# A change to a kernel

A Trainium2 kernel in Tile. Each change is traced through the code before it is run; then its result is given, and at the end why.

## The inputs

From the reference program:

~~~python
D_MODEL = 1024
BATCH = 1
SEQ = 256
DEPTH = 4
N_MIXERS = 3
HEAD_DIM = 64
PLE_DIM = 256
D_FF = 4 * D_MODEL
NORM_EPS = 1e-6
NEG_INF = -1e30
Q_BLOCK = 128
REL_BUCKETS = 32
REL_MAX_DIST = 128
REL_HEADS = D_MODEL // HEAD_DIM
DA_HEADS = D_MODEL // (2 * HEAD_DIM)
DA_IN = 3 * D_MODEL
NSA_HEADS = D_MODEL // HEAD_DIM
NSA_KV_GROUPS = 4
NSA_GROUP_SIZE = NSA_HEADS // NSA_KV_GROUPS
NSA_CMP_LEN = 32
NSA_CMP_STRIDE = 16
NSA_CMP_HIDDEN = 256
NSA_SEL_LEN = 64
NSA_TOP_N = 16
NSA_WINDOW = 512
NSA_Q_CHUNK = 64
NSA_FORCE_SCORE = 1e4
NSA_KV_DIM = NSA_KV_GROUPS * HEAD_DIM
NSA_IN = NSA_HEADS * HEAD_DIM + 6 * NSA_KV_DIM + 3 * NSA_HEADS
FOX_HEADS = D_MODEL // HEAD_DIM
FOX_IN = 3 * D_MODEL + FOX_HEADS
N_DA = (DEPTH + 2) // 3
N_NSA = (DEPTH + 1) // 3
N_FOX = DEPTH // 3
DEPTH_2 = 2
A_WIDTH = D_MODEL // 2
A_HEADS = A_WIDTH // HEAD_DIM
DILATED_BRANCHES = ((128, 1), (512, 4), (2048, 16))
BLOCK = 128
B_WIDTH = D_MODEL // 2
B_GROUPS = 4
CHUNK = 128
CONV_WIDTH = 31
def setup_inputs(seed=0):
    out = dict(first_inputs(seed))
    for name, value in second_inputs(seed + 1).items():
        if name != "x":
            out[name + "_2"] = value
    return out
def setup_inputs(seed=0):
    import zlib
    import numpy as np
    out = dict(_drawn_inputs(seed))
    spreads = {}
    factors = {'da_subln': 2.967,
     'rel_bias_2': 8.0,
     'norm1_g_2': 4.989,
     'norm2_g_2': 4.582,
     'b_ada_2': 5.853,
     'ev_gmlp_ln_g_2': 8.0,
     'ev_gmlp_ln_b_2': 8.0,
     'ev_b_s_2': 8.0,
     'od_b_dw_2': 30.737,
     'od_conv_ln_g_2': 8.0,
     'od_conv_ln_b_2': 39.389,
     'moe_b_group_2': 8.0,
     'moe_b_router_2': 8.0}
    for name, (base, spread) in spreads.items():
        noise = np.random.default_rng([zlib.crc32(name.encode()), seed]).standard_normal(out[name].shape)
        drawn = base * np.exp(spread * noise) if base else spread * noise
        out[name] = __import__('jax').numpy.asarray(drawn.astype(out[name].dtype))
    for name, factor in factors.items():
        out[name] = (out[name] * factor).astype(out[name].dtype)
    return out
~~~

## The kernel

This version passes the check below. Parts that the changes do not touch are left out, as marked.

~~~python
import math
from contextlib import ExitStack, contextmanager
from itertools import cycle, repeat
import numpy as np
import concourse.bass as bass
import concourse.tile as tile
from concourse import mybir
from concourse._compat import with_exitstack
F32 = mybir.dt.float32
F32R = mybir.dt.float32r
BF16 = mybir.dt.bfloat16
I32 = mybir.dt.int32
# ... lines 13 to 32 left out
class Net:
# ... lines 34 to 91 left out
    def pipeline(self, items, stages, us):
        state = [None] * len(items)
        for t in range(len(items) + len(stages) - 1):
            todo = [(t - k, f) for k, f in enumerate(stages) if f is not None and 0 <= t - k < len(items)]
            for i, f in todo:
                state[i] = f(items[i], state[i])
                self.fill(us / len(todo))
# ... lines 99 to 376 left out
        return self.toeplitz("T1", 4 * c)
    def toeplitz(self, name, h0):
        t = self.tm([128, 4, 256])
        M = self.tables[name, h0 // 4]
        self.nc.sync.dma_start(t, bass.AP(tensor=M.tensor, offset=M.offset + 127,
                                          ap=[[384, 128], [128 * 385, 4], [1, 256]]))
        return t
    def proj_a(self, xT, w, c0, scale=1.0, perm=False, ntile=4, outs=None):
        u = w if outs else self.unit(w, c0, perm=perm)
        res = []
        for b in range(0, ntile, 2):
            p = self.pB([128, 2, S])
            for j in range(2):
                yield from self.mm_a(p[:, j], xT, u, b + j)
            t = outs[b // 2] if outs else self.one([128, 2, S], "qk", bufs=self.bq)
            self.nc.scalar.mul(t, p, scale)
            res.append(t)
        return res
    def proj_2(self, xT, w, c0, scale=1.0):
        u = [self.piece(w[:, c0:c0 + 256])]
        p = self.pB([128, 2, S])
        for j in range(2):
            yield from self.mm_a(p[:, j], xT, u, j)
        t = self.one([128, 2, S], "qk", bufs=self.bq)
        self.nc.scalar.mul(t, p, scale)
        return t
    def out_proj(self, oT, get, h, parts=(0, 1), y=None):
        first = y is None
        y = y or self.wide()
        for i, k in enumerate(parts):
            for u in range(2):
                yield from self.mm_b(y[u], oT, [get(k, u)], h, start=first and i == 0, stop=not first or i == 1)
        return y
    def values(self, xT, w, c0, n=D, later=False, early=None):
        uv = [early or self.begin_unit(w, c0)] + [self.unit(w, c0 + c) for c in range(512, n, 512)]
        V = [self.one([128, n], "val", bufs=2) for _ in range(2)]
        def part(h, u):
            p = self.pB([128, 512])
            yield from self.mm_b(p, xT, uv[u], h)
            self.nc.scalar.copy(V[h][:, HALVES[u]], p)
        for u in range(len(uv)):
            self.now(part(0, u))
        yield
        for u in range(len(uv) - later):
            self.now(part(1, u))
        return (V, part(1, len(uv) - 1)) if later else V
    def diff_attention(self, xT, oT, half, ia, lam_init):
        nc, v, a = self.nc, self.nc.vector, self.a
        w = a["da_w_in"][ia]
        V, rest = yield from self.values(xT, w, 2048, later=True)
        lq = self.a2([128, 4, 64])
        self.bcast(a["da_lambda"][ia].rearrange("a b -> (a b)"), 256, lq.rearrange("p a b -> p (a b)"))
        e = self.small([128, 2], "lame")
        for c in range(2):
            jk = self.a2([128, 64])
            v.scalar_tensor_tensor(jk, lq[:, 2 * c], 1.0, lq[:, 2 * c + 1], op0=OP.mult, op1=OP.mult,
                                   accum_out=e[:, c:c + 1])
        nc.scalar.activation(e, e, AF.Exp)
        nlam = self.one([128, 1], "nlam")
        v.tensor_sub(nlam, e[:, 1:2], e[:, 0:1])
        v.tensor_scalar(nlam, nlam, -lam_init, None, op0=OP.add)
        sg = self.one([128, 128], "subln")
        self.bcast(a["da_subln"][ia], 128, sg)
        v.tensor_scalar(sg, sg, 1.0 - lam_init, None, op0=OP.mult)
        q, k, T, O, sums = {}, {}, {}, {}, {}
        def load(c):
            if c < 4 and c not in q:
                q[c] = self.spawn(self.proj_2(xT, w, c * 256, -0.125))
                k[c] = self.spawn(self.proj_2(xT, w, 1024 + c * 256))
                if ia:
                    T[c] = self.toeplitz("T1", 4 * c)
                else:
                    T[c] = self.spawn(self.chunk(c))
        rows = lambda c: slice(c * 64, c * 64 + 64)
        def numerators(item, _):
            b, h, grp, then = item
            c = 2 * b + grp[0] // 2
            q_, k_ = self.finish(q[c]), self.finish(k[c])
            if isinstance(T[c], Task):
                T[c] = self.finish(T[c])
# ... lines 457 to 464 stand in the diff
                lambda i, e: k_[rows(e), i % 2],
                lambda i, e: T[c][:, 2 * (i % 2) + e, (1 - h) * 128:])
            for t in (q[then], k[then]):
                self.finish(t)
            return res
# ... lines 470 to 475 stand in the diff
            rl, f = self.small([128, n, 2], "drl"), self.small([128, n], "df")
            v.reciprocal(rl, l)
            self.tick(1)
            v.scalar_tensor_tensor(f, rl[:, :, 1], nlam, l[:, :, 0], op0=OP.mult, op1=OP.mult)
            v.tensor_copy(sums[b, h][:, grp[0]:grp[0] + n], rl[:, :, 0])
            self.tick(1)
            for i in range(n):
                v.scalar_tensor_tensor(s[:, i, 0], s[:, i, 1], f[:, i:i + 1], s[:, i, 0], op0=OP.mult, op1=OP.add)
            pt = self.pB([128, n * nk, 128])
            for i in range(n):
                for kt in range(nk):
                    nc.tensor.transpose(pt[:, i * nk + kt], s[:, i, 0, kt * 128:(kt + 1) * 128], self.ident)
            self.clock += 0.22
            aT = self.one([128, 2, 128], "aT", bufs=3)
            nc.scalar.copy(aT, pt)
            return aT
        def weighed(item, aT):
            b, h, grp, _ = item
            if b:
                self.finish(rest)
            if grp[0] == 0:
                O[b, h] = self.pB([128, 4, 128])
            o = O[b, h]
            nk = h + 1
            for i, hd in enumerate(grp):
                cs = slice((4 * b + hd) * 128, (4 * b + hd + 1) * 128)
                for kt in range(nk):
                    nc.tensor.matmul(o[:, hd], aT[:, i * nk + kt], V[kt][:, cs], start=kt == 0, stop=kt == nk - 1)
            self.clock += 0.43
            if grp[-1] != 3:
                return None
            ss = self.small([128, 4], "dss")
            for hd in range(4):
                jk = self.one([128, 128], "djk", BF16)
                nc.scalar.activation(jk, o[:, hd], AF.Square, accum_out=ss[:, hd:hd + 1])
            on = self.a2([128, 512])
            return on, self.aside(normed(o, on, ss, sums[b, h]))
        def normed(o, on, ss, rl0):
            v.tensor_tensor(ss, ss, rl0, OP.mult)
            yield
            v.tensor_tensor(ss, ss, rl0, OP.mult)
            yield
            r = yield from self.rsq_steps(ss, 1.0 / 128, 4)
            v.tensor_tensor(r, r, rl0, OP.mult)
            yield
            for hd in range(4):
                self.weighted = v.scalar_tensor_tensor(on[:, hd * 128:(hd + 1) * 128], o[:, hd], r[:, hd:hd + 1], sg,
                                                       op0=OP.mult, op1=OP.mult)
                yield
        def out(item, state):
            b, h, _, _ = item
            if state is not None:
                on, chain = state
                self.settle(chain)
                if b == h == 1:
                    self.fill(4)
                self.transpose_in(on, oT, h, 512, 4 * b)
                if b == 1:
                    half(h)
                elif h:
# ... lines 536 to 542 stand in the diff
        sc = [self.pB([128, n, kn]) for _ in range(2)]
        for j, i in enumerate(grp):
            for e in range(2):
                nc.tensor.matmul(sc[e][:, j], q(i, e), k(i, e)[:, :kn], start=True, stop=True)
        self.clock += 0.86
        s = self.a2([128, n, 2, kn])
        m = self.small([128, n, 2], "am")
        l = self.small([128, n, 2], "al")
        for j, i in enumerate(grp):
            for e in range(2):
                v.tensor_tensor_reduce(s[:, j, e], sc[e][:, j], table(i, e), 1.0, 3e38, OP.add, OP.min,
                                       m[:, j, e:e + 1])
                self.tick()
                nc.scalar.activation(s[:, j, e], s[:, j, e], AF.Exp, bias=m[:, j, e:e + 1], scale=-1.0,
                                     accum_out=l[:, j, e:e + 1])
        return s, l
    def turned(self, h, grp, s):
        nc = self.nc
        nk = h + 1
        pt = self.pB([128, 4, 128])
        for b in range(4):
            j, e, kt = b // (2 * nk), b // nk % 2, b % nk
            nc.tensor.transpose(pt[:, b], s[:, j, e, kt * 128:(kt + 1) * 128], self.ident)
        pT = self.a2([128, 4, 128])
        nc.scalar.copy(pT, pt)
        self.clock += 0.44
        return pT
    def weigh(self, h, grp, pT, v_, o):
        nk = h + 1
        for j, i in enumerate(grp):
            for kt in range(nk):
                for e in range(2):
                    self.nc.tensor.matmul(o(i, e), v_(i, e, kt), pT[:, (2 * j + e) * nk + kt],
                                          start=kt == 0, stop=kt == nk - 1)
        self.clock += 0.44
    def attention(self, blocks, load, v_, oT, half, us, rest=None):
        rows = lambda e: slice(64 * e, 64 * e + 64)
        O, loaded = {}, {0: load(0)}
        rest = rest and self.spawn(rest)
        def numerators(item, _):
            b, h, grp, then = item
            c = 2 * b + grp[0] // 2
            q, k, table = loaded[c]
            q_, k_ = self.finish(q), self.finish(k)
            if c + 1 < 2 * blocks and c + 1 not in loaded:
                loaded[c + 1] = load(c + 1)
            if c == 3 and h == 0:
                half(-2)
            res = self.scores(
                h, grp,
                lambda m, e: q_[rows(e), m % 2, h * 128:(h + 1) * 128],
                lambda m, e: k_[rows(e), m % 2],
                lambda m, e: table(h, m % 2, e))
            for t in loaded[then][:2]:
                self.finish(t)
            return res
        def transposed(item, state):
            s, l = state
            v = self.nc.vector
            v.reciprocal(l, l)
            self.weighted = v.tensor_tensor(s, s, l[:, :, :, None].to_broadcast(s.shape), OP.mult)
            return self.turned(item[1], item[2], s)
        def weighed(item, pT):
            b, h, grp, _ = item
            if b and rest:
                self.finish(rest)
            if grp[0] == 0:
                O[b, h] = self.pB([128, 4, 128])
            self.weigh(h, grp, pT, lambda m, e, kt: v_(b, m, e, kt), lambda m, e: O[b, h][rows(e), m])
            if grp[-1] == 3:
                self.into(oT, h, 4 * b, O[b, h])
                return True
        def out(item, done):
            b, h, _, _ = item
            if done:
                if b == blocks - 1:
                    half(h)
                elif h:
                    half(-1)
        self.pipeline(self.quads(blocks), [numerators, transposed, weighed, out], us)
    @staticmethod
    def quads(blocks):
        items = []
        for b in range(blocks):
            first = [(b, 0, (0, 1)), (b, 1, (0,))]
            if b < blocks - 1:
                items += first + [(b, 1, (1,)), (b, 0, (2, 3))]
            else:
                items += first + [(b, 0, (2, 3)), (b, 1, (1,))]
            items += [(b, 1, (2,)), (b, 1, (3,))]
        of = [2 * b + g[0] // 2 for b, _, g in items]
        return [i + (t,) for i, t in zip(items, of[1:] + of[-1:])]
# ... lines 635 to 702 left out
    def nsa_attention(self, xT, oT, half):
# ... lines 704 to 804 left out
        def numerators(item, _):
            gp, h, br, grp = item
# ... lines 807 to 809 left out
            return self.scores(
                h, grp,
# ... lines 812 to 814 left out
        def transposed(item, state):
            gp, h, br, grp = item
# ... lines 817 to 824 left out
            for j, r in enumerate(grp):
# ... lines 826 to 829 left out
            return self.turned(h, grp, s)
        def weighed(item, pT):
            gp, h, br, grp = item
            if br == 0 and grp[0] == 0:
# ... lines 834 to 843 left out
            for j, r in enumerate(grp):
# ... lines 845 to 851 left out
        def out(item, _):
            gp, h, br, _ = item
            if gp == 1 and br == 2:
                half(h)
            elif br == 2 and h == 0:
                half(-2)
# ... lines 858 to 860 left out
        self.pipeline(items, [numerators, transposed, weighed, out], 1.4)
    def fox_attention(self, xT, oT, half):
# ... lines 863 to 891 left out
        self.attention(2, load, lambda b, m, e, kt: V[kt][:, (8 * b + 2 * m + e) * 64:(8 * b + 2 * m + e + 1) * 64],
                       oT, half, 4.0, rest)
# ... lines 894 to 1035 left out
    def even_mixer(self, xT, oT, half):
# ... lines 1037 to 1048 left out
        def part(h):
            done[h] = done.get(h, 0) + 1
            if done[h] == 2:
                half(h)
# ... lines 1053 to 1097 left out
    def odd_mixer(self, xT, oT, half):
# ... lines 1099 to 1215 left out
        def weighed(*ms):
# ... lines 1217 to 1227 left out
        for f, ms, us in ((scores, (0,), 0), (scores, (1,), 0), (keep, (0, 1), 3), (scores, (2,), 3),
                          (between, (0, 1), 2), (scores, (3,), 0), (weighed, (0, 1), 1), (keep, (2, 3), 3),
                          (between, (2, 3), 4), (weighed, (2, 3), 0)):
# ... lines 1231 to 1235 left out
        half(-3)
# ... lines 1237 to 1260 left out
        for h in range(2):
            self.transpose_in(y[h], oT, h, 512, 0, 0.5)
            half(h)
# ... lines 1264 to 1314 left out
        R.ones, R.before = [], []
        before = self.t2([128, 128])
        nc.gpsimd.memset(before, 1.0)
        nc.gpsimd.affine_select(before, before, pattern=[[1, 128]], compare_op=OP.is_gt, fill=0.0, base=0,
                                channel_multiplier=-1)
# ... lines 1320 to 1793 left out
    def mixed(self, mix, oT, w, order=(0, 1)):
# ... lines 1795 to 1805 left out
        def half(h):
            if h == -3:
                tasks[0] = tasks[1] = self.spawn(together())
            elif h < 0:
                tasks[h % 2] = self.spawn(self.out_proj(oT, get, h % 2, order[:1]))
            elif h == 0:
                if 0 in tasks:
                    y = self.finish(tasks[0])
                    if 1 in tasks and tasks[1] is tasks[0]:
                        y = y[0]
                    tasks[0] = self.spawn(self.out_proj(oT, get, 0, order[1:], y))
                else:
                    tasks[0] = self.spawn(self.out_proj(oT, get, 0, order))
        self.half, self.ahead = half, lambda k: [get(k, u) for u in range(2)]
# ... lines 1820 to 1826 left out
        return (self.finish(tasks[0]), begin,
                lambda y, u: self.now(self.mm_b(y[u], oT, [get(order[1], u)], 1, start=False)))
    def first_layer(self, i, mix, oT, w_out, after):
        nc, v = self.nc, self.nc.vector
        ng = self.a["norm_g"][i]
        xg, r2 = {}, {}
        y, begin, end = self.mixed(mix, oT, w_out)
        raws = [self.load(self.a["mlp_w1"][i, k * 512:(k + 1) * 512, :512]) for k in range(2)]
        mT = self.xT_new()
        if i == 3:
            self.pools = ExitStack()
            self.rt = self.pools.enter_context(self.tc.tile_pool(name="rt", bufs=1, reuse_waits="tile"))
        with self.phase(f"mlp{i}", 4, 4):
            g1, g2 = self.bcast(ng[1]), self.bcast(ng[2])
            gg = self.tm()
            with self.behind(self.weighted):
                v.tensor_tensor(gg, g1, g2, OP.mult)
                for h in range(2):
                    xg[h] = self.tm()
                    for n in HALVES:
                        v.tensor_tensor(xg[h][:, n], self.x[h][:, n], g2[:, n], OP.mult)
            def enter(y, h):
                r = self.rstd(y)
                for n, yn in zip(HALVES, y):
                    t = self.t2([128, 512])
                    v.scalar_tensor_tensor(t, yn, r, gg[:, n], op0=OP.mult, op1=OP.mult)
                    v.tensor_add(xg[h][:, n], xg[h][:, n], t)
                return r
            def update(y, h, r):
                for n, yn in zip(HALVES, y):
                    v.scalar_tensor_tensor(yn, yn, r, g1[:, n], op0=OP.mult, op1=OP.mult)
                    v.tensor_add(self.x[h][:, n], self.x[h][:, n], yn)
                r = self.rstd([self.x[h]])
                r2[h] = self.one([128, 1], f"r2{h}")
                v.tensor_tensor(r2[h], r, r, OP.mult)
            r0 = enter(y, 0)
            y1 = begin()
            for u in range(2):
                end(y1, u)
            pc = self.piece(self.a["ple_w"][i])
            u1 = [self.high(raw, 4 * k) for k, raw in enumerate(raws)]
            with self.behind(self.weighted):
                for u, raw in zip(u1, raws):
                    self.low(u, raw)
            self.transpose_in(xg[0], mT, 0)
            pT = self.ple_in(i)
            r1 = enter(y1, 1)
            self.ple_proj(pc, pT)
            last = self.transpose_in(xg[1], mT, 1)
            with self.behind(*last):
                update(y, 0, r0)
                update(y1, 1, r1)
            g3 = self.bcast(ng[3])
            Y, last = self.mlp(i, mT, u1)
            if i == 3:
                self.router_loads()
            xT = self.xT_new()
            y = [self.wide(), self.wide()]
            self.post_norm(Y[0], g3, 0, r2[0])
            with self.behind(*last):
                ug = [self.unit_apart(self.a["ple_gate_w"][i], 0)]
            for h in range(2):
                last = self.transpose_in(self.x[h], xT, h)
                if h == 0:
                    with self.behind(*last):
                        ug.append(self.unit(self.a["ple_gate_w"][i], 512))
                    self.post_norm(Y[1], g3, 1, r2[1])
                for u in range(2):
                    self.now(self.mm_b(y[h][u], xT, ug[u], h))
        after(lambda h: self.gated(y[h], h, i == 3))
    def store(self, h):
        self.nc.sync.dma_start(self.out[0, h * 128:(h + 1) * 128, :], self.x[h])
    def run(self, stop=None, start=0):
        a = self.a
        self.constants()
        self.leak, self.tables = 0.2, {}
        self.step(self.spawn(self.bias_table(a["rel_bias"], a["bucket_1"], 16, "T1")))
        self.spawn(self.ada_setup())
        li = lambda i: 0.8 - 0.6 * math.exp(-0.3 * i)
        done = lambda h: self.half(h)
# ... lines 1907 to 1916 stand in the diff
        def mixer(n, hT, oT):
            make, _, bufs, lows = layers[n]
            with self.phase(f"mix{n}", *bufs):
                self.lows = cycle(lows)
                yield from make(hT, oT)
                self.lows = repeat(self.nc.vector)
        state = {}
        def enter(n, update=None):
            if n == 5:
                hT, x1 = update
            else:
                hT = self.xT_new()
            oT = self.xT_new()
            if n == 4:
                self.routing = [self.router(l, *loaded) for l, loaded in enumerate(self.loaded)]
            if n < 4:
                g = self.bcast(a["norm_g"][n, 0])
                pre = lambda h: self.normed(g, h)
            else:
                if n == 4:
                    G, sh = self.mod_row(0, 1), self.mod_row(0, 0)
                    pre = lambda h: self.modulated(G, sh, h)
                else:
                    mix = mixer(n, hT, oT)
                    next(mix)
                    self.whole(self.modulated_in(hT, 1, x1))
                    return mix, oT
            mix, self.begin_unit = mixer(n, hT, oT), self.unit_apart if n == 4 else self.unit
            for h in range(2):
                if update:
                    update(h)
                if h:
                    x1, _ = pre(h)
                else:
                    xn, last = pre(h)
                    done = last
                    self.transpose_in(xn, hT, 0)
            with self.behind(done):
                next(mix)
            self.hold = self.transpose_in(x1, hT, 1)
            return mix, oT
        def after(n):
            def f(update):
                if n == stop:
                    for h in range(2):
                        update(h)
                        self.store(h)
                else:
                    state["mix"] = enter(n + 1, update)
            return f
        state["mix"] = enter(start)
        for n in range(start, 6):
            mix, oT = state["mix"]
            if n < 4:
                self.first_layer(n, mix, oT, layers[n][1], after(n))
            else:
                self.second_layer(n - 4, mix, oT, after(n))
            if stop == n:
                return
@with_exitstack
def net_kernel(ctx, tc, a, out, stop=None, start=0):
    Net(ctx, tc, a, out).run(stop, start)
def _bucket_onehot(max_dist):
    d = 255 - np.arange(256)
    big = 16 + (np.log(np.maximum(d, 1) / 16.0) / math.log(max_dist / 16) * 16).astype(np.int32)
    b = np.where(d < 16, d, np.minimum(big, 31))
    return (np.arange(32)[:, None] == b[None, :]).astype(np.float32)
def layout(inputs):
    arrays = {k: np.ascontiguousarray(v) for k, v in inputs.items()}
    arrays["bucket_1"] = _bucket_onehot(128)
    arrays["bucket_2"] = _bucket_onehot(2048)
    d = 255 - np.arange(256)
    n = (d <= 128).astype(np.int32) + (d % 4 == 0) + (d % 16 == 0)
    lc = np.where(n > 0, -np.log(np.maximum(n, 1)), BIG).astype(np.float32)
    arrays["branches"] = np.ascontiguousarray(np.broadcast_to(lc, (8, 256)))
    arrays["giota16"] = np.ascontiguousarray(np.broadcast_to(np.array(GROUPS)[np.arange(16) // 4], (128, 16)).astype(np.float32))
    arrays["iota16"] = np.ascontiguousarray(np.broadcast_to(np.arange(16, dtype=np.float32), (128, 16)))
    row, col = np.arange(60)[:, None], np.arange(128)[None, :]
    same = (row % 15) == (col % 16)
    arrays["nsa_sel"] = np.stack(
# ... lines 1997 to 2011 left out
~~~

## The check

Each version is built for the chip and then run in the instruction-level simulator with its race detector on. The run must end, and the outputs must be finite and agree with the reference within bounds. A version can fail by a data race, a semaphore race, a deadlock, NaN or inf, wrong values, a read of memory that it has not written, or a refusal by the build. The simulator fills memory that was never written with NaN and refuses most reads of bytes that still belong to an earlier tile. Tile gives a tile its slot at its first write; tiles of one tag take their slots in the order in which the code first writes them, while other ready work may be reordered; a deadlock over slots is found when the kernel is built.

## Change 1, to the kernel above

~~~diff
--- before.py
+++ after.py
@@ -457,8 +457,6 @@
             load(c + 1)
             if c == h == 0 and grp[0] == 0:
                 self.fill(1.5)
-            if c == 3 and h == 0:
-                half(-2)
             res = self.scores(
                 h, grp,
                 lambda i, e: q_[rows(e), i % 2, h * 128:(h + 1) * 128],
@@ -470,6 +468,8 @@
         def transposed(item, state):
             b, h, grp, _ = item
             s, l = state
+            if b and h == 0 and grp[0] == 2:
+                half(-2)
             n, nk = len(grp), h + 1
             if grp[0] == 0:
                 sums[b, h] = self.small([128, 4], "rl0")
@@ -536,7 +536,7 @@
                     half(-1)
         load(0)
         rest = self.spawn(rest)
-        self.pipeline(self.quads(2), [numerators, transposed, weighed, None, out], 2.2)
+        self.pipeline(self.quads(2), [numerators, None, transposed, weighed, None, out], 2.2)
     def scores(self, h, grp, q, k, table):
         nc, v = self.nc, self.nc.vector
         kn, n = 128 * (h + 1), len(grp)
@@ -1907,10 +1907,10 @@
         da = lambda ia, i: (lambda hT, oT: self.diff_attention(hT, oT, done, ia, li(i)))
         vector = self.nc.vector
         layers = [
-            (da(0, 0), a["da_w_out"][0], (0, 0, 5, 8), (vector,)),
+            (da(0, 0), a["da_w_out"][0], (0, 0, 6, 8), (vector,)),
             (lambda hT, oT: self.nsa_attention(hT, oT, done), a["nsa_w_out"][0], (0, 3, 5, 4), (vector,)),
             (lambda hT, oT: self.fox_attention(hT, oT, done), a["fox_w_out"][0], (0, 3, 6, 7), (vector,)),
-            (da(1, 3), a["da_w_out"][1], (0, 0, 5, 8), (vector,)),
+            (da(1, 3), a["da_w_out"][1], (0, 0, 6, 8), (vector,)),
             (lambda hT, oT: self.even_mixer(hT, oT, done), None, (0, 4, 6, 4), (vector,)),
             (lambda hT, oT: self.odd_mixer(hT, oT, done), None, (0, 10, 1, 4), (vector,)),
         ]
~~~

### Trace

1. The hunks in order.
 - `numerators`: loses `if c == 3 and h == 0: half(-2)`.
 - `transposed`: gains `if b and h == 0 and grp[0] == 2: half(-2)` after unpacking `s, l`. It touches `tasks[0]`, `oT` and a `wide()` result.
 - `pipeline`: the stage list becomes `[numerators, None, transposed, weighed, None, out]`.
 - `layers`: the tuples of both `da` layers go from `(0, 0, 5, 8)` to `(0, 0, 6, 8)`.

2. Item list of `quads(2)` as (b, h, grp): 0=(0,0,01), 1=(0,1,0), 2=(0,1,1), 3=(0,0,23), 4=(0,1,2), 5=(0,1,3), 6=(1,0,01), 7=(1,1,0), 8=(1,0,23), 9=(1,1,1), 10=(1,1,2), 11=(1,1,3). `numerators` runs item i at tick i. `transposed` moves from i+1 to i+2, `weighed` from i+2 to i+3, `out` from i+4 to i+5. The filter `f is not None` leaves `state[i]` alone in an empty stage, so `(s, l)` reaches `transposed` intact. The range has 17 ticks, and `out(11)` falls on t=16, the last.

3. Does `half(-2)` read `oT` too early? It spawns `out_proj(oT, get, 0, order[:1])`, which reads the b=0 half for h=0. `transpose_in(on, oT, h, 512, 4 * b)` writes that in `out(3)`, at t=8. The new condition holds for item 8 only, at t=10. Before the change these were t=7 and t=8. Leaving the call in `numerators(8)` at t=8 would have put it ahead of `out(3)` in the same tick; the move avoids exactly this.

4. The other calls: `out(5)` at t=10 reaches `half(-1)`, after `transposed(8)` in the same tick because todo runs in stage order. `out(8)` at t=13 calls `half(0)`, which finds `tasks[0]` and finishes it before passing `y`. The partial sum starts with part `order[0]` and continues with `start=False`, in the same order as before. `half(1)` has no branch in the printed `half`.

5. Are the `a2` slots enough? At the allocation in `numerators(8)`, s6 and s7 have not been transposed, and `on` of item 3 is pending (`weighed` t=6, `out` t=8). With s8 that is 4 tiles. At t=8 `weighed(5)` adds another `on` after s6 is used: s7, s8 and two `on` make 4. Last items: at t=11 s9, s10, s11 and `on` of item 8 (allocated in `weighed(8)` at t=11, later in the tick) stay within that. Early on, `lq` and the two `jk` are used before item 0. Whether the third number is the `a2` count is in left-out lines, but either 5 or 6 covers 4.

6. Small tiles: `l`, named "al", is written in `numerators(i)` and read in `transposed(i)`. At t=8 l6, l7 and l8 are live, where two were before. With two slots, l8 would wait for `transposed(6)`, and the in-order queues would close a cycle. The depth of `small` is left out. Indirect evidence exists in "rl0": when `transposed(7)` writes the `sums[1,1]` tile, `sums[1,0]` is live and `sums[0,1]` is needed until the chain of item 5 nears its end at `out(5)`. That points to at least three slots, though chain steps taken at `tick()` could shorten it. No printed line shows a shortage.

7. "rl0", "drl", "df", "dss" and `aT` (`bufs=3`) live between `transposed` and `out`, whose spacing is unchanged: `transposed` to `weighed` is one tick and `weighed` to `out` two. "am" dies inside `scores`.

8. PSUM: the `sc` pair is read inside `scores`, so its life does not stretch. `pt` dies in `transposed`. O tiles overlap as before, since `weighed` and `out` shift together. `wide` results for both halves now start at t=10 instead of t=8 and 9, so they are held no longer than before. `q`, `k` and `T` are read in `numerators` alone, and `load` is untouched; `finish(rest)` still precedes the first b=1 matmul in `weighed(6)`.

9. Space: the largest `a2` tile holds n·2·kn = 512 elements, 2 KiB in fp32. One more slot costs 2 KiB per partition in the `da` phases. `fox` already runs with 6 there plus 3 in the second place and 7 qk. The full total cannot be formed.

10. Weighing: ordering of `oT` closes at t=8 against t=10, and `s` slots close at 4. The riskiest access is the longer-lived `l`, supported only by the similar depth of "rl0"; space comes next. The forecast is a pass, with a slot deadlock on "al" as the leading alternative.

Verdict before the run: it passes the check (chance of passing: 83 in 100).

### Result

The version passed the check.

## Why change 1 passed

A near version read memory that it had not written, or went out of bounds:

~~~text
RuntimeError: Attempt to read data for sbuf tensor xTh_92 (id: 15) accessed memory that's uninitialized
~~~

From that version to this one:

~~~diff
--- before.py
+++ after.py
@@ -458,6 +458,4 @@
             if c == h == 0 and grp[0] == 0:
                 self.fill(1.5)
-            if c == 3 and h == 0:
-                half(-2)
             res = self.scores(
                 h, grp,
@@ -471,4 +469,6 @@
             b, h, grp, _ = item
             s, l = state
+            if b and h == 0 and grp[0] == 2:
+                half(-2)
             n, nk = len(grp), h + 1
             if grp[0] == 0:
~~~

The riskiest point is when the first part of the output projection reads `oT`. With `[numerators, None, transposed, weighed, None, out]`, `out` runs five ticks after `numerators`. Item 3, (0, 0, (2, 3)), therefore reaches `self.transpose_in(on, oT, h, 512, 4 * b)` at t=8. That call fills the h=0 columns for b=0.

Item 8, (1, 0, (2, 3)), is the item with `c == 3 and h == 0`, and its `numerators` also runs at t=8. `todo` is built in stage order, so `numerators(8)` comes first, and `self.fill(us / len(todo))` follows each stage call. In the near version `half(-2)` still stood there. Its `out_proj` could be traced before the write existed, so no dependency could make it wait. This fits the message that `xTh_92` is uninitialized; that `xTh_92` is `oT` is likely, since the message does not name the reader.

The passing version calls `half(-2)` under `if b and h == 0 and grp[0] == 2` in `transposed`. For item 8 that is t=10, two ticks after the write. In the older kernel the write came at t=7 and the call at t=8. The rule comes from the code: a spawned reader must be traced after its producer.

On a chip. No chip run of this version is shown, and a pass in the simulator leaves that open.

The trace in hindsight. The forecast was right. Step 3 decided it, with the write at t=8 and the call at t=10, and it also foretold the near version's failure. The run refutes no step, but step 6 overreaches where it says that two "al" slots would close a cycle: if "al" has a tag of its own, not shared with "drl" and the other small tiles, `transposed(6)` does not read `l8`, and Tile may place that ready work ahead of the waiting first write of `l8`, so there would be a wait and no cycle. The recount gives 17 ticks, `out(11)` at t=16, `out(5)` at t=10, `out(8)` at t=13, at most four live 2 KiB `a2` tiles and three live `l` tiles. Steps 5, 6 and 9 rested on left-out lines: which number in the tuple is the `a2` count, how deep `small` is, and the total of the space. The pass settles that three "al" tiles cause no deadlock and that the space suffices. It does not settle which number sets which pool.

To carry over. When a stage is added to a software pipeline, recompute the tick and the order within the tick of each call that spawns a reader of a later stage's output. Check that it still falls after the call that writes the data.
